# A change to a kernel

A Trainium2 kernel in raw Bass. Each change is traced through the code before it is run; then its result is given, and at the end why.

## The inputs

From the reference program:

~~~python
D_MODEL = 1024
BATCH = 1
SEQ = 2048
DEPTH = 1
DEC_BATCH = 1
DEC_SEQ = 64
PAST_LEN = 512
CHUNK = 64
D_MIX = D_MODEL
D_SSD = D_MIX // 2
P_SSD = 64
H_SSD = D_SSD // P_SSD
G_SSD = 2
HG_SSD = H_SSD // G_SSD
N_STATE = 64
CONV_W = 4
D_CONV = D_SSD + 2 * G_SSD * N_STATE
D_ATT = D_MIX - D_SSD
HD_ATT = 64
H_ATT = D_ATT // HD_ATT
Q_BLOCK = 128
D_IN = D_SSD + D_CONV + H_SSD + 3 * D_ATT + H_ATT
N_EGROUPS = 4
EXPERTS_PER_GROUP = 4
N_EXPERTS = N_EGROUPS * EXPERTS_PER_GROUP
TOP_K = 2
D_EXPERT = D_MODEL // 2
MOE_BLOCK = 256
EPS = 1e-6
NEG_BIG = -1e30
kernel_name = 'hymba_ssd_fox_hmoe_stream_step'
~~~

The reference program's inputs, by name, type and shape:

~~~text
x_prompt: float32 [1, 2048, 1024]
x_sample: float32 [1, 64, 1024]
c_prompt: float32 [1, 1024]
c_sample: float32 [1, 1024]
cache_k: float32 [1, 1, 512, 8, 64]
cache_v: float32 [1, 1, 512, 8, 64]
cache_logf: float32 [1, 1, 512, 8]
state_conv: float32 [1, 1, 3, 768]
state_ssm: float32 [1, 1, 8, 64, 64]
norm1_w: float32 [1, 1024]
w_ada: float32 [1, 1024, 6144]
b_ada: float32 [1, 6144]
w_in: float32 [1, 1024, 2832]
conv_w: float32 [1, 4, 768]
conv_b: float32 [1, 768]
dt_bias: float32 [1, 8]
a_log: float32 [1, 8]
d_skip: float32 [1, 8]
ssd_norm_w: float32 [1, 512]
f_bias: float32 [1, 8]
attn_norm_w: float32 [1, 512]
w_out: float32 [1, 1024, 1024]
norm2_w: float32 [1, 1024]
w_rg: float32 [1, 1024, 4]
b_rg: float32 [1, 4]
w_re: float32 [1, 4, 1024, 4]
b_re: float32 [1, 4, 4]
w_gate: float32 [1, 16, 1024, 512]
w_up: float32 [1, 16, 1024, 512]
w_down: float32 [1, 16, 512, 1024]
final_norm_w: float32 [1024]
w_ada_f: float32 [1024, 2048]
b_ada_f: float32 [2048]
~~~

## The kernel

This version passes the check below. Parts that the changes do not touch are left out, as marked.

~~~python
from contextlib import ExitStack
import concourse.bass as bass
from concourse import mybir
F32 = mybir.dt.float32
F32R = mybir.dt.float32r
I32 = mybir.dt.int32
U32 = mybir.dt.uint32
ACT = mybir.ActivationFunctionType
ALU = mybir.AluOpType
AX = mybir.AxisListType
P = 128
D = 1024
KD = D // P
# ... lines 14 to 17 left out
NT = NT_P + 1
# ... lines 19 to 21 left out
H = 8
HD = 64
NST = 64
# ... lines 25 to 35 left out
NG = 4
# ... lines 37 to 39 left out
R = NE + NG
# ... lines 41 to 50 left out
    def sem(name):
        handles.append(nc.alloc_semaphore(prefix + name))
        return handles[-1]
# ... lines 54 to 81 left out
        last = pe.matmul(out[q, :], c.c_pad[:, k, :], w[:, k - k0, :], start=k < 4, stop=k >= 4)
# ... lines 83 to 85 left out
        last = pe.matmul(out[:, 2 * j:2 * j + 2], both[:, j * P:(j + 1) * P], c.sel[:], start=True, stop=True)
# ... lines 87 to 91 left out
def modulation(nc, c, a, chunks, w_hi, w_lo):
    CH = MOD_CH
    NFIRST = 4
    with ExitStack() as ctx:
        sb = lambda n, s, d=F32: ctx.enter_context(nc.sbuf_tensor(n, s, d))
# ... lines 97 to 100 left out
        both = sb("both", [P, CH])
        sem = stage_semaphores(nc, ctx, "m_")
# ... lines 103 to 126 left out
        def _(act):
# ... lines 128 to 138 left out
            act.activation(c.neg_a[:], c.params[:, 2 * H:3 * H], ACT.Exp).then_inc(negA, 1)
# ... lines 140 to 143 left out
        def _(pe):
            pe.wait_ge(c_silu, 1)
            pe.transpose(ps[2][:, 0:16], srow[:], c.ident[0:16, 0:16])
            pe.transpose(ps[2][:, 128:128 + V_ALL], vrow[:], c.ident[0:V_ALL, 0:V_ALL]).then_inc(small_T, 1)
# ... lines 148 to 175 left out
def load_split_weights(ctx, nc, sem, tag, chunks, w_hi, w_lo, width):
# ... lines 177 to 188 left out
    def round_hi(act):
        for k in range(KD):
            act.wait_ge(loaded[k % RING], 16 * n_dma * (k // RING + 1))
            act.activation(w_hi[:, k, :], stage[:, k % RING, :], ACT.Copy).then_inc(rounded, 1)
    def take_lo(dve):
        for k in range(KD):
            dve.wait_ge(rounded, k + 1)
            dve.tensor_tensor(w_lo[:, k, :], stage[:, k % RING, :], w_hi[:, k, :].bitcast(F32), ALU.subtract).then_inc(split, 1)
# ... lines 197 to 202 left out
def ssd_weights(nc, ctx, a):
    rows = lambda k, lo, hi: a["w_in"][0][k * P:(k + 1) * P, lo:hi]
    chunks = [[(0, H, rows(k, CA, CA + H)), (H, DTF, rows(k, C_F, C_F + H)), (DTF, WA, rows(k, 0, CA))] for k in range(KD)]
    return chunks, [ctx.enter_context(nc.sbuf_tensor(n, [P, KD, WA], F32R)) for n in ("wa_hi", "wa_lo")]
def ssd_branch(nc, c, a, weights, qkv_weights):
    GW = WA // 3
    with ExitStack() as ctx:
        sb = lambda n, s, d=F32: ctx.enter_context(nc.sbuf_tensor(n, s, d))
        sem = stage_semaphores(nc, ctx, "a_")
        w_hi, w_lo = weights
# ... lines 213 to 215 left out
        h_hi, h_lo = sb("ah_hi", [P, KD, P], F32R), sb("ah_lo", [P, KD, P], F32R)
        zx = sb("zx", [P, WA])
        xraw = sb("xraw", [P, NC, CW - 1 + P])
        conv, xbc = sb("conv", [P, NC, P]), sb("xbc", [P, NC, P])
# ... lines 220 to 226 stand in the diff
        seg, mm = sb("seg", [P, H, P]), sb("mm", [P, H, P])
        y, yskip = sb("y", [P, DS]), sb("yskip", [P, DS])
        state, cdl = sb("state", [P, DS]), sb("cdl", [P, 4])
        ssm_rows, ssm0 = sb("ssm_rows", [P, 2, P]), sb("ssm0", [P, 2, P])
        pb = lambda n, w: ctx.enter_context(nc.psum_tensor(n, [P, w], F32))
        p_h, p_zx, p_xs, p_s, p_y = pb("p_h", 1024), pb("p_zx", 1536), pb("p_xs", 512), pb("p_s", 512), pb("p_y", 512)
        p_hv = p_h[:].rearrange("p (k t) -> p k t", t=P)
        p_acum, p_cb, p_lft = p_s[:, 0:2 * H], (p_s[:, 16:16 + P], p_y[:, P:2 * P]), p_s[0:H, 272:400]
        (x_loaded, ssq_ready, ms_ready, ln_ready, rs_ready, xn_ready, xT_done, h32_act, h32_dve, hhi_ready, hlo_ready,
         h_stored, proj_done, zx_ready, xbc_T, xraw_ready, zs_ready, conv_step, conv_ready, carried, xbc_ready, dt_step,
         dt_exp, dt_ln, dt_ready, lf_stored) = map(sem, (
# ... lines 238 to 252 stand in the diff
        def _(sp):
            sp.dma_start(x[:], a["x_prompt"][0, 0:P, :]).then_inc(x_loaded, 16)
            sp.sem_inc(y_stored, 16)
# ... lines 256 to 259 left out
            def load_x(i):
                sp.wait_ge(xn_ready, i)
                if isinstance(i, int) and i == LAST:
# ... lines 263 to 266 left out
            def step(i, nxt=True, front=True, back=True):
                if front:
                    sp.wait_ge(hlo_ready, i * 2 + 2)
                    flat = lambda t: t[:].rearrange("p k t -> p (k t)").bitcast(F32)
                    sp.dma_start(c.h_hi[bass.ds(i, 1)].rearrange("o p d -> (o p) d"), flat(h_hi)).then_inc(h_stored, 16)
                    sp.dma_start(c.h_lo[bass.ds(i, 1)].rearrange("o p d -> (o p) d"), flat(h_lo)).then_inc(h_stored, 16)
# ... lines 273 to 277 left out
                if front:
                    sp.wait_ge(dt_ready, i + 1)
                    if isinstance(i, int) and i == LAST:
# ... lines 281 to 290 left out
            for k in range(EARLY):
                qkv_weights.load(sp, k, wb_loaded)
# ... lines 293 to 298 left out
            sp.dma_start(a["conv_prompt"][0, 0], zx[P - CW + 1:P, DTF + DS:]).then_inc(conv_out, 16)
            sp.wait_ge(carried, LAST)
            with nc.allow_non_contiguous_dma(reason="three rows"):
# ... lines 302 to 307 stand in the diff
            step(NT, nxt=False, front=False)
            ssm_store(2, a["ssm_sample"])
            sp.wait_ge(conv_out, 32)
            sp.wait_ge(ssm_stored, 128)
            sp.wait_ge(y_stored, 16 * (NT + 1))
# ... lines 313 to 324 stand in the diff
            def project(i, g, back):
                if back:
                    pe.wait_ge(zx_ready, i * 3 - 2 + g)
                for k in range(KD):
# ... lines 329 to 331 left out
                    last = product3(pe, p_zx[:, g * 512:g * 512 + GW], h_hi[:, k, :], h_lo[:, k, :], w_hi[:, k, cols], w_lo[:, k, cols],
                                    k == 0, k == KD - 1)
                last.then_inc(proj_done, 1)
            def step(i, nxt=True, front=True, back=True):
                if front:
                    project(i, 0, back)
# ... lines 338 to 354 stand in the diff
                    last.then_inc(xs_T, 1)
                    pe.wait_ge(lft_ready, i)
                    pe.wait_ge(ein_step, i)
                    pe.transpose(p_y[:, 0:P], xbc[:, 4, :], c.ident[:])
                    pe.matmul(p_cb[1], xbc[NST:, 4, :], xbc[NST:, 5, :], start=True, stop=True)
                    pe.matmul(p_cb[0], xbc[0:NST, 4, :], xbc[0:NST, 5, :], start=True, stop=True).then_inc(btok_T, 1)
# ... lines 361 to 364 left out
                if back:
                    pe.wait_ge(m_ready, i)
                    pe.wait_ge(xdt_ready, i)
                    pe.wait_ge(xs_ready, i)
                    for hh in range(H):
                        cols = slice(hh * HD, (hh + 1) * HD)
                        last = pe.matmul(p_xs[:, cols], mm[:, hh, :], xdt[:, cols], start=True, stop=True)
                    last.then_inc(yd_done, 1)
                    pe.wait_ge(btok_ready, i)
                    pe.matmul(p_y[:], xbc[:, 5, :], state[:], start=True, stop=True).then_inc(yo_done, 1)
                    pe.wait_ge(xw_ready, i)
                    pe.wait_ge(lft_ready, i)
                    pe.matmul(p_s[:], b_tok[:], xw[:], start=True, stop=True).then_inc(sm_done, 1)
                if front:
                    pe.wait_ge(zx_ready, i * 3 + 3)
                    if nxt:
# ... lines 381 to 387 stand in the diff
            def ssm_out(tiles):
                pe.wait_ge(st_ready, tiles + 1)
                pe.wait_ge(y_ready, tiles + 1)
                for g in range(2):
                    for j in range(2):
                        at = (2 * g + j) * P
                        last = pe.transpose(p_y[:, at:at + P], state[:, at:at + P], c.ident[:])
# ... lines 395 to 403 left out
            for j in range(2):
                last = pe.transpose(p_xs[:, j * P:(j + 1) * P], ssm0[:, j, :], c.ident[:])
# ... lines 406 to 411 left out
        def _(act):
# ... lines 413 to 415 left out
            def scale(i):
# ... lines 417 to 419 left out
                act.activation(st[:, 3:4], st[:, 2:3], ACT.Exp, scale=-0.5).then_inc(rs_ready, 1)
            def modulate(i, group, first=False):
                act.wait_ge(xT_done, i + 2)
                for k in range(KD // 2):
                    last = act.activation(h32[:, k, :], p_hv[:, k, :], ACT.Identity, bias=c.mod_t[:, group, M_SH1 + k:M_SH1 + k + 1],
                                          scale=c.mod_t[:, group, M_SC1 + k:M_SC1 + k + 1])
                last.then_inc(h32_act, 1)
                if not first:
                    act.wait_ge(proj_done, i * 3 + 3)
                    act.wait_ge(h_stored, i * 32 + 32)
                act.wait_ge(h32_act, i + 2)
                act.activation(h_hi[:, 0:4, :], h32[:, 0:4, :], ACT.Copy).then_inc(hhi_ready, 1)
                act.wait_ge(h32_dve, i + 2)
                act.activation(h_hi[:, 4:8, :], h32[:, 4:8, :], ACT.Copy).then_inc(hhi_ready, 1)
            def step(i, nxt=True, front=True, back=True, group=0):
                if nxt:
                    square(i)
                if back:
# ... lines 438 to 441 left out
                    if not (isinstance(i, int) and i == 1):
                        act.wait_ge(yo_done, i - 1)
                    act.activation(xbc[:], conv[:], ACT.Silu).then_inc(xbc_ready, 1)
                    load_functions(nc, act, LN_EXP)
# ... lines 446 to 459 stand in the diff
                        if back and g == 0:
                            act.wait_ge(xbc_T, i)
                            act.wait_ge(dt_step, i * 9)
                            if isinstance(i, int) and i == LAST:
                                act.wait_ge(conv_out, 16)
                        act.activation(zx[:, g * GW:(g + 1) * GW], p_zx[:, g * 512:g * 512 + GW], ACT.Copy).then_inc(zx_ready, 1)
                        if g == 0:
                            act.wait_ge(dt_step, i * 9 + 3)
                            act.activation(t16[:, 3, :], t16[:, 2, :], ACT.Exp, scale=-1.0).then_inc(dt_exp, 1)
# ... lines 469 to 473 left out
                if front:
# ... lines 475 to 478 left out
                    act.activation(xraw[:, :, CW - 1:], p_hv[:, 0:NC, :], ACT.Copy).then_inc(xraw_ready, 1)
                    for q in range(NC):
                        last = act.activation(conv[:, q, :], p_hv[:, q, :], ACT.Identity, bias=c.vcol[:, V_CB + q:V_CB + q + 1],
                                              scale=c.vcol[:, V_CW + NC * (CW - 1) + q:V_CW + NC * (CW - 1) + q + 1])
                    last.then_inc(conv_first, 1)
# ... lines 484 to 504 left out
        def _(pool):
            heads = lambda t: t.rearrange("p (h d) -> p h d", d=HD)
            wide = lambda t: t.unsqueeze(2).to_broadcast([P, H, HD])
            def step(i):
                pool.wait_ge(xs_ready, i)
# ... lines 510 to 512 left out
                pool.wait_ge(e_ready, i)
                pool.wait_ge(st_ready, i)
                pool.tensor_tensor(heads(xw[:]), heads(xdt[:]), wide(e_out[:, 2 * H:]), ALU.mult).then_inc(xw_ready, 1)
# ... lines 516 to 518 left out
        def _(dve):
# ... lines 520 to 527 left out
            def modulate(i, group, first=False):
# ... lines 529 to 535 left out
                for half in range(2):
                    ks = slice(4 * half, 4 * half + 4)
                    dve.wait_ge(hhi_ready, i * 2 + 3 + half)
                    dve.tensor_tensor(h_lo[:, ks, :], h32[:, ks, :], h_hi[:, ks, :].bitcast(F32), ALU.subtract).then_inc(hlo_ready, 1)
            def step(i, nxt=True, front=True, back=True, group=0):
                if nxt and not back:
                    mean_square(i)
                if back:
                    dve.wait_ge(conv_first, i)
                    if isinstance(i, int) and i == NT:
# ... lines 546 to 557 left out
                    dve.tensor_copy(xraw[:, :, 0:CW - 1], xraw[:, :, P:P + CW - 1]).then_inc(carried, 1)
                    dve.wait_ge(s_done, i)
                    dve.tensor_copy(e_in[:, 0:2 * H], p_acum).then_inc(ein_step, 1)
# ... lines 561 to 571 stand in the diff
                    heads = lambda t: t.rearrange("p (h d) -> p h d", d=HD)
                    wide = lambda t: t.unsqueeze(2).to_broadcast([P, H, HD])
                    dve.wait_ge(xs_ready, i)
# ... lines 575 to 580 stand in the diff
                    last.then_inc(m_ready, 1)
                if front:
                    dve.wait_ge(zx_ready, i * 3 + 1)
# ... lines 584 to 595 left out
                    small(lambda: dve.scalar_tensor_tensor(out=t(6), in0=t(4), scalar=-1.0, in1=t(3), op0=ALU.add, op1=ALU.subtract))
# ... lines 597 to 599 left out
                    small(lambda: dve.tensor_tensor(t(9), t(5), t(8), ALU.subtract))
# ... lines 601 to 604 left out
                    rows = slice(0, P)
                    if isinstance(i, int) and i == LAST:
                        dve.memset(dt[DEC:P, :], 0.0)
# ... lines 608 to 614 stand in the diff
                    for part, (src, done) in enumerate(((p_y, yo_done), (p_xs, yd_done))):
                        dve.wait_ge(done, i)
                        if part == 0:
                            dve.wait_ge(y_stored, i * 16)
                            dve.tensor_tensor(heads(y[:]), heads(src[:]), wide(e_out[:, 0:H]), ALU.mult).then_inc(y_step, 1)
# ... lines 620 to 627 left out
                    for g in range(2):
                        rows = slice(g * NST, (g + 1) * NST)
                        last = dve.tensor_copy(cdl[rows, :], e_out[rows, H + 4 * g:H + 4 * g + 4])
                    last.then_inc(st_step, 1)
                    dve.wait_ge(st_step, i * 2 - 1)
                    for g in range(2):
                        rows = slice(g * NST, (g + 1) * NST)
                        sv = state[rows, g * 256:(g + 1) * 256].rearrange("p (h d) -> p h d", d=HD)
                        last = dve.tensor_tensor(sv, sv, cdl[rows, :].unsqueeze(2).to_broadcast([NST, 4, HD]), ALU.mult)
# ... lines 637 to 639 left out
                    for g in range(2):
                        rows = slice(g * NST, (g + 1) * NST)
                        sv = state[rows, g * 256:(g + 1) * 256]
                        last = dve.tensor_tensor(sv, sv, p_s[rows, g * 256:(g + 1) * 256], ALU.add)
# ... lines 644 to 649 stand in the diff
            normalize(-1, first=True)
            modulate(-1, 0, first=True)
            step(0, back=False)
# ... lines 653 to 661 left out
            for g in range(2):
                rows = slice(g * NST, (g + 1) * NST)
                last = dve.tensor_copy(state[rows, g * 256:(g + 1) * 256], p_xs[rows, 0:256])
            last.then_inc(ssm0_copied, 1)
            dve.wait_ge(ssm0_copied, 1)
            step(NT, nxt=False, front=False)
EARLY = 7
class QkvWeights:
# ... lines 670 to 684 stand in the diff
        return self.raw_early[:, k, :] if k < EARLY else self.raw_late[:, k - EARLY, :]
    def load(self, sp, k, done):
        sp.dma_start(self.raw(k), self.a["w_in"][0][k * P:(k + 1) * P, C_Q:C_Q + WB]).then_inc(done, 16)
    def load_h(self, sp, c, pair, tile, done, tiles=2):
        for dst, src in ((self.h_hi, c.h_hi), (self.h_lo, c.h_lo)):
            sp.dma_start(dst[:, pair, 0:tiles].bitcast(F32).rearrange("p t k m -> p t (k m)"),
                         src[tile:tile + tiles].rearrange("t p d -> p t d")).then_inc(done, 16)
def qkv_projection(nc, c, a, weights):
# ... lines 693 to 699 left out
    for n in range(NCH + 1):
# ... lines 701 to 704 left out
        tiles += [dict(n=n, tile=4 * n + t, pair=PAIRS[n][t // 2], slot=t % 2) for t in ORDER[n]]
    NU = len(units)
    banked = [u for u in range(NU) if units[u]["kind"] != "cache"]
    cached = [u for u in range(NU) if units[u]["kind"] == "cache"]
    refill = {}
# ... lines 710 to 716 stand in the diff
    def program():
        todo = list(acts)
        u = x = 0
# ... lines 720 to 735 left out
    with ExitStack() as ctx:
        sb = lambda n, s, d=F32: ctx.enter_context(nc.sbuf_tensor("b_" + n, s, d))
        sem = stage_semaphores(nc, ctx, "b_")
        w_hi, h_hi, h_lo = weights.hi, weights.h_hi, weights.h_lo
# ... lines 740 to 743 left out
        wa, both = sb("wa", [P, 2, KD // 2, CH]), sb("both", [P, CH])
# ... lines 745 to 748 left out
        h_loaded = [sem(f"h_loaded{i}") for i in range(3)]
        (unit_done, hi_ready, k32_ready, lo_ready, v_done, v_out, kr_done, kr_out, cache_loaded) = map(sem, (
# ... lines 751 to 754 left out
        half_done, mod_copied, mod_turned, mod_biased, mod_scaled, row_T, row_out, row_stored = map(sem, (
# ... lines 756 to 758 left out
        w_loaded, w_rounded, w_split, cl_loaded, cl_turned, ones_set, summed, f_rounded, f_split, f_turned, neg_out = map(sem, (
# ... lines 760 to 769 left out
        def width(u):
            return 512 if units[u]["kind"] == "cache" else pixel_width(units[u]["n"])
        def tokens(x):
# ... lines 773 to 780 stand in the diff
                sp.dma_start(cl[:, t, :], a["cache_logf"][0, 0, t * P:(t + 1) * P, :]).then_inc(cl_loaded, 16)
            weights.load_h(sp, c, 2, 6, h_loaded[2])
            sp.dma_start(k_rows[:], a["cache_k"][0, 0, 0:2 * P].rearrange("(t p) h d -> p t (h d)", p=P)).then_inc(cache_loaded, 16)
# ... lines 784 to 808 left out
            for what, n in program():
                if what == "unit":
                    store_unit(n)
                elif what == "v":
                    if n in refill:
                        pair, tile, count = refill[n]
# ... lines 815 to 845 left out
        def _(pe):
            seen = set()
            def unit(u):
                un = units[u]
                if un["kind"] == "cache":
# ... lines 851 to 855 left out
                    for j in range(4):
                        last = pe.transpose(p_k[t % 2][:, j * P:(j + 1) * P], src[:, t % 2, j * P:(j + 1) * P], c.ident[:])
                    last.then_inc(unit_done, 1)
                    return
# ... lines 860 to 866 stand in the diff
                if b >= NB:
                    pe.wait_ge(lo_ready, banked[b - NB] + 1)
                cols = slice(j * P, (j + 1) * P)
                if len(pairs) == 2:
                    out = p_u[b % NB][:].rearrange("p (a t m) -> p a t m", t=2, m=P)
                    pick = lambda h, k: h[:, pairs[0]:pairs[1] + 1:pairs[1] - pairs[0], :, k, :]
                else:
                    out = p_u[b % NB][:, 0:P]
                    pick = lambda h, k: h[:, pairs[0], 0, k, :]
                for k in range(KD):
                    if u == 0:
                        pe.wait_ge(w_split, k + 1)
                    last = product3(pe, out, w_hi[:, k, cols], weights.lo(k)[:, cols], pick(h_hi, k), pick(h_lo, k), k == 0, k == KD - 1)
                last.then_inc(unit_done, 1)
            def times_v(x):
# ... lines 882 to 884 left out
                for k in range(KD):
                    last = product3(pe, p_v[x % 2][:], h_hi[:, t["pair"], t["slot"], k, :], h_lo[:, t["pair"], t["slot"], k, :],
                                    w_hi[:, k, 8 * P:], weights.lo(k)[:, 8 * P:], k == 0, k == KD - 1)
# ... lines 888 to 899 left out
            for what, n in program():
# ... lines 901 to 928 left out
                elif what == "rows":
                    pe.wait_ge(mod_scaled, 4)
                    pe.transpose(p_mod[:, 0:P], c.mod_t[:].rearrange("p g j -> p (g j)"), c.ident[:]).then_inc(row_T, 1)
        @block.scalar
        def _(act):
            def unit(u):
# ... lines 935 to 940 left out
                if un["kind"] == "k":
# ... lines 942 to 946 left out
                    act.activation(k32[:, un["j"] - 4, 0:w], src, ACT.Copy).then_inc(k32_ready, 1)
                act.activation(hi[:, u % RING, 0:w], src, ACT.Copy, scale=HD ** -0.5 if un["kind"] == "q" else 1.0).then_inc(hi_ready, 1)
            def take_v(x):
# ... lines 950 to 954 left out
                act.activation(v[:, x % 2, :], p_v[x % 2][:], ACT.Copy).then_inc(v_out, 1)
            def take_k(x):
# ... lines 957 to 959 left out
                act.activation(k_rows[:, x % 2, :], p_k[x % 2][:], ACT.Copy).then_inc(kr_out, 1)
            for k in range(KD):
                if k >= EARLY:
                    act.wait_ge(w_loaded, 16 * (k - EARLY + 1))
                act.activation(w_hi[:, k, :], weights.raw(k), ACT.Copy).then_inc(w_rounded, 1)
# ... lines 965 to 972 left out
        def _(dve):
            dve.memset(f_ones, 1.0)
            dve.memset(both[0:H, :], 1.0).then_inc(ones_set, 1)
            for k in range(KD):
                dve.wait_ge(w_rounded, k + 1)
                dve.tensor_tensor(weights.lo(k), weights.raw(k), w_hi[:, k, :].bitcast(F32), ALU.subtract).then_inc(w_split, 1)
            dve.wait_ge(ones_set, 1)
            for what, n in program():
                if what == "cache_f":
                    dve.wait_ge(cl_turned, 1)
                elif what == "sum":
# ... lines 984 to 987 left out
                    ones = f_ones if n == 0 else both[0:H, 0:w]
                    dve.tensor_tensor_scan(F[:, lo_:hi_], ones, src, init, ALU.mult, ALU.add).then_inc(summed, 1)
# ... lines 990 to 994 left out
                    dve.scalar_tensor_tensor(out=f_lo[:, 0:w], in0=F[:, lo_:hi_], scalar=-1.0, in1=f_hi[:, 0:w].bitcast(F32),
                                             op0=ALU.mult, op1=ALU.subtract).then_inc(f_split, 1)
# ... lines 997 to 1000 left out
                elif what == "unit":
# ... lines 1002 to 1004 left out
                    dve.scalar_tensor_tensor(out=lo[:, n % RING, 0:w], in0=bank_of(n)[:, 0:w], scalar=HD ** -0.5 if un["kind"] == "q" else 1.0,
                                             in1=hi[:, n % RING, 0:w].bitcast(F32), op0=ALU.mult, op1=ALU.subtract).then_inc(lo_ready, 1)
# ... lines 1007 to 1021 left out
def attention(nc, c, a, out_weights):
# ... lines 1023 to 1026 left out
    NPS = 3
# ... lines 1028 to 1098 left out
    with ExitStack() as ctx:
        sb = lambda n, s, d=F32: ctx.enter_context(nc.sbuf_tensor("c_" + n, s, d))
        sem = stage_semaphores(nc, ctx, "c_")
# ... lines 1102 to 1108 left out
        ident_r, ones_r = sb("ident_r", [P, P], F32R), sb("ones_r", [P, P], F32R)
# ... lines 1110 to 1112 left out
        p_s = [ctx.enter_context(nc.psum_tensor(f"c_ps{i}", [P, 512], F32)) for i in range(NPS)]
# ... lines 1114 to 1119 left out
        (pool_consts, dve_consts, masks_ready, m_done, mx_done, nm_ready, dg_ready, row_done, row_ready, s_done, exp_done, pv_done, acc_done,
         odd_out, ot_out, sums_done, sums_out, or_T, rinv_ready, o_ready) = map(sem, (
# ... lines 1122 to 1133 left out
        def _(sp):
            raw = lambda t: t.bitcast(F32)
            def load_max(h, q, k, done):
                s = h % 2
                rows = slice(h * HD, (h + 1) * HD)
# ... lines 1139 to 1141 left out
            def load(h, q, k, tiles, done, past=True):
                s = h % 2
                rows = slice(h * HD, (h + 1) * HD)
# ... lines 1145 to 1164 left out
            for h in range(H):
                if h + 2 < H:
                    wait(sp, s_done, last_item[h])
# ... lines 1168 to 1200 left out
        def _(pe):
# ... lines 1202 to 1232 left out
            def scores(i):
# ... lines 1234 to 1258 left out
                pe.matmul(out[:, cols], k2[0:ROW + 1, s, kc], q2[0:ROW + 1, s, qc], start=False, stop=True).then_inc(s_done, 1)
# ... lines 1260 to 1268 left out
            def sums(ci):
# ... lines 1270 to 1272 left out
                pe.matmul(p_o[ci % 2][0:VW, 0:w], c.ones[:, 0:VW], acc[:, ci % 2, 0:w], start=True, stop=True).then_inc(sums_done, 1)
# ... lines 1274 to 1282 left out
            pe.wait_ge(masks_ready, 1)
# ... lines 1284 to 1297 left out
        def _(act):
# ... lines 1299 to 1301 left out
            act.activation(neg_qk_r[:], c.neg_qk[:], ACT.Copy).then_inc(masks_ready, 1)
            for what, n in program():
                if what == "scores":
                    it = items[n]
                    cols = columns(it)
                    wait(act, s_done, n)
                    wait(act, pv_done, n - RING)
                    wait(act, acc_done, n - RING)
                    act.activation(pr[:, n % RING, cols], p_s[n % NPS][:, cols], ACT.Exp,
                                   bias=c.neg_f[:, it["h"], it["key"]:it["key"] + 1]).then_inc(exp_done, 1)
                elif what == "times_v" and items[n]["last"]:
# ... lines 1313 to 1317 left out
                    act.activation(odd[:, ci % 2, first:w], p_o[ci % 2][HD:, first:w], ACT.Copy).then_inc(odd_out, 1)
                elif what == "sums":
# ... lines 1320 to 1322 left out
                    act.activation(ot[HD:, n % 2, 0:w], p_o[n % 2][HD:VW, 0:w], ACT.Copy).then_inc(sums_out, 1)
        @block.vector
        def _(dve):
            def reduce(x):
# ... lines 1327 to 1346 left out
                if x == rounds[ci]["pieces"][-1]:
# ... lines 1348 to 1350 left out
                    dve.tensor_tensor(dg[:, ci % 2, 0:k, :], c.ident[:].unsqueeze(1).to_broadcast([P, k, P]),
                                      nm[:, ci % 2, 0:k].bitcast(F32).unsqueeze(2).to_broadcast([P, k, P]), ALU.mult).then_inc(dg_ready, 1)
# ... lines 1353 to 1357 left out
            for what, n in program():
# ... lines 1359 to 1374 left out
                elif what == "finish":
# ... lines 1376 to 1383 left out
                    dve.tensor_tensor(orow[:, s, r["tile0"]:r["tile0"] + k, :], out[:, :, 0:HD],
                                      rinv[:, 0:k, :].to_broadcast([P, k, HD]), ALU.mult).then_inc(o_ready, 1)
class OutWeights:
    LOADS = 3 * KD
    def __init__(self, nc, ctx, a):
        self.a = a
        with nc.sbuf_tensor("d_w_lo", [P, KD, D], F32R, side="right") as self.lo:
# ... lines 1391 to 1402 left out
def output_projection(nc, c, a, out_weights, weights, router):
    with ExitStack() as ctx:
        sb = lambda n, s, d=F32: ctx.enter_context(nc.sbuf_tensor("d_" + n, s, d))
        sem = stage_semaphores(nc, ctx, "d_")
# ... lines 1407 to 1411 left out
        rows = sb("rows", [P, 2, 3, D])
# ... lines 1413 to 1419 left out
        (mix_loaded, small_loaded, ssq, ms, ln, rs, mixn_ready, mT_done, m32_act, m32_dve, hi_ready, lo_ready, prod_done,
         gated, x2_ready, x2_stored, ssq2, ms2, ln2, rs2, h2_scaled, h2_ready, h2_stored, hT_done, hT_act, hT_dve, lg_done, lg_out,
         lgT_done, lg_ready, x_zeroed, lg_turning) = map(sem, (
# ... lines 1423 to 1427 left out
        (empty_set, iotas, zeroed, spare_zeroed, early_loaded, scattered, route_step, sub_ready, e_ready, oh_ready, gap_ready, counted,
         counts_out, dest_ready) = map(sem, ("empty_set", "iotas", "zeroed", "spare_zeroed", "early_loaded", "scattered", "route_step", "sub_ready",
# ... lines 1430 to 1448 left out
        def _(sp):
# ... lines 1450 to 1459 left out
            def step(t, s, pair):
# ... lines 1461 to 1466 left out
                if t == 0:
                    sp.wait_ge(iotas, 1)
                    sp.dma_start(c.slot_tok.rearrange("(p b) o -> p (b o)", p=P), empty[:].rearrange("p b o -> p (b o)")).then_inc(zeroed, 16)
                    sp.dma_start(c.x2[TP:, :].rearrange("p (j d) -> p j d", d=P), c.zeros[:].unsqueeze(1).to_broadcast([P, KD, P])).then_inc(spare_zeroed, 16)
# ... lines 1471 to 1478 left out
            for g in range(2):
                for r, m in enumerate((M_G1, M_SC2, M_SH2)):
                    sp.dma_start(rows[:, g, r, :], mod_row(c, g, m)).then_inc(small_loaded, 16)
# ... lines 1482 to 1564 left out
        def _(act):
# ... lines 1566 to 1568 left out
            def root2(i):
# ... lines 1570 to 1572 left out
                act.activation(st[:, 11:12], st[:, 10:11], ACT.Exp, scale=-0.5).then_inc(rs2, 1)
# ... lines 1574 to 1579 left out
            def round_m(i, s):
                wait(act, prod_done, i * 2 - 2)
                act.wait_ge(m32_act, i + 1)
                act.activation(m_hi[:, s, 0:4, :], m32[:, 0:4, :], ACT.Copy).then_inc(hi_ready, 1)
                act.wait_ge(m32_dve, i + 1)
                act.activation(m_hi[:, s, 4:8, :], m32[:, 4:8, :], ACT.Copy).then_inc(hi_ready, 1)
            def scale(i):
# ... lines 1587 to 1594 left out
                act.activation(st[:, 6:8], st[:, 4:6], ACT.Exp, scale=-0.5).then_inc(rs, 1)
            def step(t, s, pair):
# ... lines 1597 to 1603 left out
                if is_tile(t - 2):
                    act.wait_ge(hT_done, t - 1)
                    act.activation(hT[:, 0:4, :], p_t[:, 0:512].rearrange("p (k t) -> p k t", t=P), ACT.Copy).then_inc(hT_act, 1)
# ... lines 1607 to 1614 left out
                if is_tile(t - 2):
                    act.wait_ge(lg_done, t - 1)
                    wait(act, lgT_done, t - 2)
                    act.activation(lgT[:], p_l[:, 0:P], ACT.Copy).then_inc(lg_out, 1)
                if t in (-2, -1):
                    for half in (t + 2,):
                        cols = slice(half * 512, (half + 1) * 512)
                        for k in range(KD):
                            act.activation(w_hi[:, k, cols], out_weights.raw[:, k, cols], ACT.Copy).then_inc(rounded, 1)
# ... lines 1624 to 1629 left out
        def _(dve):
# ... lines 1631 to 1636 left out
            def weigh(i, s):
# ... lines 1638 to 1642 left out
                for half in range(2):
                    ks = slice(4 * half, 4 * half + 4)
                    dve.wait_ge(hi_ready, i * 2 + 1 + half)
                    dve.tensor_tensor(m_lo[:, s, ks, :], m32[:, ks, :], m_hi[:, s, ks, :].bitcast(F32), ALU.subtract).then_inc(lo_ready, 1)
            def norm2(i):
# ... lines 1648 to 1651 left out
                dve.scalar_tensor_tensor(out=h2[:], in0=x2[:], scalar=st[:, 11:12], in1=rows[:, group, 1, :], op0=ALU.mult, op1=ALU.mult).then_inc(h2_scaled, 1)
                dve.wait_ge(h2_scaled, i + 1)
                dve.tensor_tensor(h2[:], h2[:], rows[:, group, 2, :], ALU.add).then_inc(h2_ready, 1)
# ... lines 1655 to 1663 left out
            def residual(i, s, pair):
                group = 1 if isinstance(i, int) and i == LAST else 0
                wait(dve, x2_stored, i * 16)
                for half in range(2):
                    cols = slice(half * 512, (half + 1) * 512)
                    dve.wait_ge(prod_done, i * 2 + 1 + half)
                    dve.tensor_tensor(x2[:, cols], p_o[:, cols], rows[:, group, 0, cols], ALU.mult).then_inc(gated, 1)
                dve.wait_ge(gated, i * 2 + 2)
                dve.wait_ge(x_loaded[s], pair * 16 + 16)
                dve.tensor_tensor(x2[:], x2[:], x[:, s, :], ALU.add).then_inc(x2_ready, 1)
            def step(t, s, pair):
# ... lines 1675 to 1689 left out
                if t in (-2, -1):
                    for half in (t + 2,):
                        cols = slice(half * 512, (half + 1) * 512)
                        for k in range(KD):
                            dve.wait_ge(rounded, half * KD + k + 1)
                            dve.tensor_tensor(w_lo[:, k, cols], out_weights.raw[:, k, cols], w_hi[:, k, cols].bitcast(F32), ALU.subtract).then_inc(split, 1)
# ... lines 1696 to 1703 left out
                for b in range(LASTB):
                    if t == FIRST[b] + 1:
                        dve.wait_ge(e_ready, b + 1)
# ... lines 1707 to 1722 left out
            dve.tensor_reduce(fold[:], c.ident[:].rearrange("p (q r) -> p r q", q=4)[:, 0:R, :], AX.X, ALU.add).then_inc(fold_ready, 1)
# ... lines 1724 to 1726 left out
            dve.wait_ge(e_ready, LASTB + 1)
# ... lines 1728 to 1732 left out
class Router:
# ... lines 1734 to 1736 left out
        sb = lambda n, s, d=F32: ctx.enter_context(nc.sbuf_tensor("r_" + n, s, d))
# ... lines 1738 to 1758 left out
    def subtract(self, dve, then, c, batch, done):
# ... lines 1760 to 1762 left out
        dve.tensor_tensor(short(self.g4), gl, col(0).unsqueeze(2).to_broadcast([P, n, NG]), ALU.subtract).then_inc(done, 1)
    def group_exp(self, act, c, batch, done):
        gl, el, short, col = self.parts(c, batch)
        act.activation(short(self.e4), short(self.g4), ACT.Exp).then_inc(done, 1)
    def choose(self, dve, then, c, batch, done):
# ... lines 1768 to 1779 left out
        four = lambda t: t.rearrange("p t (g e) -> p t g e", e=4)
        wide = lambda t: t.unsqueeze(3).to_broadcast([P, n, NG, 4])
        pick = (lambda t, x: t[:, x]) if n < NG else (lambda t, x: t[:, :, x])
# ... lines 1783 to 1796 left out
    def gap_exp(self, act, c, batch, done):
        gl, el, short, col = self.parts(c, batch)
        act.activation(col(6), col(5), ACT.Exp).then_inc(done, 1)
# ... lines 1800 to 1848 left out
        sb = lambda n, k, f: ctx.enter_context(nc.sbuf_tensor("x_raw_" + n, [P, k, f], F32))
# ... lines 1850 to 1855 left out
        sb = lambda n, k, f, d: ctx.enter_context(nc.sbuf_tensor("x_" + n, [P, k, f], d))
# ... lines 1857 to 1862 left out
def experts(nc, c, a, weights, router):
    KF = FE // P
    with ExitStack() as ctx:
        sb = lambda n, s, d=F32: ctx.enter_context(nc.sbuf_tensor("x_" + n, s, d))
        sem = stage_semaphores(nc, ctx, "e_")
        (raw_g, g_hi, g_lo, _, _), (raw_u, u_hi, u_lo, _, _), (raw_d, d_hi, d_lo, _, _) = weights.gate, weights.up, weights.down
        src, dst, wg = sb("src", [P, 1], I32), sb("dst", [P, 1], I32), sb("wg", [P, 2], I32)
        rows, gate2 = sb("rows", [P, D]), sb("gate2", [P, D])
# ... lines 1871 to 2171 left out
        sb = lambda n, s, d=F32: ctx.enter_context(nc.sbuf_tensor("z_" + n, s, d))
        sem = stage_semaphores(nc, ctx, "z_")
# ... lines 2174 to 2238 left out
def build(nc, a):
    c = Shared()
    with ExitStack() as ctx:
        sb = lambda n, s, d=F32: ctx.enter_context(nc.sbuf_tensor(n, s, d))
        dram = lambda n, s, d=F32: nc.dram_tensor(n, s, d).ap()
        c.ident, c.ones, c.zeros = sb("ident", [P, P]), sb("ones", [P, P]), sb("zeros", [P, P])
        c.tri, c.tri_strict = sb("tri", [P, P]), sb("tri_strict", [P, P])
        c.neg_ts, c.neg_qk = sb("neg_ts", [P, P]), sb("neg_qk", [P, P])
        c.sign = sb("sign", [P, 2 * H])
        c.params = sb("params", [P, 4 * H])
        c.neg_a = sb("neg_a", [P, H])
# ... lines 2250 to 2255 left out
        c.h_hi = dram("h_hi", [NT, P, D])
        c.h_lo = dram("h_lo", [NT, P, D])
# ... lines 2258 to 2264 left out
        with ExitStack() as keep:
            c.scratch = keep.enter_context(nc.sbuf_tensor("scratch", [P, TK], F32))
            c.logf_t = c.scratch[0:H, 0:TP]
            qkv_weights = QkvWeights(nc, keep, a)
# ... lines 2269 to 2282 left out
        with ExitStack() as held:
            weights = ExpertWeights(nc, held, a)
# ... lines 2285 to 2316 left out
~~~

## The check

Each version is built for the chip and then run in the instruction-level simulator with its race detector on. The run must end, and the outputs must be finite and agree with the reference within bounds. A version can fail by a data race, a semaphore race, a deadlock, NaN or inf, wrong values, a read of memory that it has not written, or a refusal by the build. The simulator fills memory that was never written with NaN and refuses most reads of bytes that still belong to an earlier tile.

## Change 1, to the kernel above

~~~diff
--- before.py
+++ after.py
@@ -220,7 +220,9 @@
         zs = sb("zs", [P, DS])
         t16 = sb("t16", [P, 10, 2 * H])
         lf = sb("lf", [P, H])
-        dt, dA = sb("dt", [P, H]), sb("dA", [P, H])
+        dt, dA = sb("dt", [P, H]), sb("dA", [P, 64])
+        pick, acT, neg_ac = sb("pick", [64, H], F32R), sb("acT", [64, P], F32R), sb("neg_ac", [P, H])
+        ident_r, mask_r = sb("a_ident_r", [P, P], F32R), sb("a_mask_r", [P, P], F32R)
         e_in, e_out = sb("e_in", [P, 3 * H]), sb("e_out", [P, 3 * H])
         xs, xdt, xw = sb("xs", [P, DS]), sb("xdt", [P, DS]), sb("xw", [P, DS])
         b_tok = sb("b_tok", [P, P])
@@ -238,15 +240,18 @@
             "x_loaded", "ssq_ready", "ms_ready", "ln_ready", "rs_ready", "xn_ready", "xT_done", "h32_act", "h32_dve",
             "hhi_ready", "hlo_ready", "h_stored", "proj_done", "zx_ready", "xbc_T", "xraw_ready", "zs_ready", "conv_step",
             "conv_ready", "carried", "xbc_ready", "dt_step", "dt_exp", "dt_ln", "dt_ready", "lf_stored"))
-        (xs_T, btok_T, s_done, at_done, xs_ready, btok_ready, ein_step, ein_ready, e_ready, seg_ready, decay_ready, m_ready,
+        (xs_T, btok_T, s_done, at_done, xs_ready, btok_ready, ein_step, ein_ready, e_ready, decay_ready, m_ready,
          xdt_ready, xw_ready, yd_done, yo_done, sm_done, y_step, y_ready, y_stored, st_step, st_ready, lft_ready) = map(sem, (
-            "xs_T", "btok_T", "s_done", "at_done", "xs_ready", "btok_ready", "ein_step", "ein_ready", "e_ready", "seg_ready",
+            "xs_T", "btok_T", "s_done", "at_done", "xs_ready", "btok_ready", "ein_step", "ein_ready", "e_ready",
             "decay_ready", "m_ready", "xdt_ready", "xw_ready", "yd_done", "yo_done", "sm_done", "y_step", "y_ready",
             "y_stored", "st_step", "st_ready", "lft_ready"))
         (x_zeroed, carry_zeroed, conv_out, conv_in, ssm_in, ssm_T, ssm_copied, ssm_stored, ssm0_T, ssm0_copied) = map(sem, (
             "x_zeroed", "carry_zeroed", "conv_out", "conv_in", "ssm_in", "ssm_T", "ssm_copied", "ssm_stored", "ssm0_T",
             "ssm0_copied"))
+        ac_done, ac_rounded, ac_split, neg_ac_ready, masks_ready = map(sem, ("ac_done", "ac_rounded", "ac_split", "neg_ac_ready", "masks_ready"))
+        p_ac = p_y[0:64, 256:384]
         skip_ready, wb_loaded, conv_first = sem("skip_ready"), sem("wb_loaded"), sem("conv_first")
+        qh_loaded = sem("qh_loaded")
         block = ctx.enter_context(nc.Block())
         LAST = NT - 1
         @block.sync
@@ -302,6 +307,10 @@
                 for q in range(NC):
                     sp.dma_start(xraw[:, q, 0:CW - 1], a["state_conv"][0, 0].rearrange("i (q p) -> q p i", p=P)[q]).then_inc(conv_in, 16)
             step(LAST, nxt=False)
+            sp.wait_ge(proj_done, 3 * NT)
+            sp.wait_ge(h_stored, 32 * 8)
+            for pair, tile in ((0, 0), (1, 2)):
+                qkv_weights.load_h(sp, c, pair, tile, qh_loaded)
             sp.wait_ge(zx_ready, 3 * LAST + 3)
             sp.dma_start(a["conv_sample"][0, 0], zx[DEC - CW + 1:DEC, DTF + DS:]).then_inc(conv_out, 16)
             ssm_store(1, a["ssm_prompt"])
@@ -313,12 +322,13 @@
             sp.wait_ge(h_stored, 32 * NT)
             sp.wait_ge(lf_stored, 16 * NT)
             sp.wait_ge(wb_loaded, 16 * EARLY)
+            sp.wait_ge(qh_loaded, 16 * 4)
         @block.tensor
         def _(pe):
             def turn_x(i, back):
                 pe.wait_ge(xn_ready, i + 2)
                 if back:
-                    pe.wait_ge(seg_ready, i)
+                    pe.wait_ge(decay_ready, i)
                 for k in range(KD):
                     last = pe.transpose(p_h[:, k * P:(k + 1) * P], xn[:, k * P:(k + 1) * P], c.ident[:])
                 last.then_inc(xT_done, 1)
@@ -338,17 +348,22 @@
                 if back:
                     pe.wait_ge(dt_ready, i)
                     pe.wait_ge(st_ready, i)
-                    pe.matmul(p_s[:, 0:H], c.tri[:], dA[:], start=True, stop=True)
-                    pe.matmul(p_s[:, H:2 * H], c.ones[:], dA[:], start=True, stop=True)
+                    pe.matmul(p_ac, dA[:], c.tri[:], start=True, stop=True).then_inc(ac_done, 1)
+                    pe.matmul(p_s[:, 0:H], c.tri[:], dA[:, 0:H], start=True, stop=True)
+                    pe.matmul(p_s[:, H:2 * H], c.ones[:], dA[:, 0:H], start=True, stop=True)
                     pe.transpose(p_lft, lf[:], c.ident[:]).then_inc(s_done, 1)
-                    pe.wait_ge(conv_first, i)
-                    for hh in range(H):
-                        last = pe.matmul(p_h[:, hh * P:(hh + 1) * P], dA[:, hh:hh + 1].to_broadcast([P, P]), c.tri[:],
-                                         start=True, stop=True)
-                    last.then_inc(at_done, 1)
                 if front:
                     project(i, 1, back)
                 if back:
+                    pe.wait_ge(conv_first, i)
+                    pe.wait_ge(masks_ready, 1)
+                    pe.wait_ge(ac_split, i)
+                    for b in range(2):
+                        four = slice(b * 512, b * 512 + 512)
+                        pe.matmul(p_h[:, four].rearrange("p (h t) -> p h t", t=P), ident_r[:], mask_r[:].unsqueeze(1).to_broadcast([P, 4, P]), start=True, stop=False)
+                        for hh in range(4 * b, 4 * b + 4):
+                            last = pe.matmul(p_h[:, hh * P:(hh + 1) * P], pick[:, hh:hh + 1].to_broadcast([64, P]), acT[:], start=False, stop=hh % 4 == 3)
+                    last.then_inc(at_done, 1)
                     pe.wait_ge(xbc_ready, i)
                     for q in range(4):
                         last = pe.transpose(p_xs[:, q * P:(q + 1) * P], xbc[:, q, :], c.ident[:])
@@ -381,7 +396,7 @@
                         pe.wait_ge(h32_act, i + 2)
                         pe.wait_ge(h32_dve, i + 2)
                     elif back:
-                        pe.wait_ge(seg_ready, i)
+                        pe.wait_ge(decay_ready, i)
                     for q in range(NC):
                         last = pe.transpose(p_h[:, q * P:(q + 1) * P], zx[:, DTF + DS + q * P:DTF + DS + (q + 1) * P], c.ident[:])
                     last.then_inc(xbc_T, 1)
@@ -446,14 +461,21 @@
                 if nxt:
                     scale(i)
                 if back:
+                    act.wait_ge(ac_done, i)
+                    act.activation(acT[:], p_ac, ACT.Copy).then_inc(ac_rounded, 1)
+                    act.wait_ge(ein_ready, i)
+                    act.activation(e_out[:], e_in[:], ACT.Exp).then_inc(e_ready, 1)
+                    act.wait_ge(neg_ac_ready, i)
+                    act.wait_ge(at_done, i)
+                    if not (isinstance(i, int) and i == 1):
+                        act.wait_ge(m_ready, i - 1)
+                    for hh in range(H):
+                        last = act.activation(seg[:, hh, :], p_h[:, hh * P:(hh + 1) * P], ACT.Exp, bias=neg_ac[:, hh:hh + 1])
+                    last.then_inc(decay_ready, 1)
                     act.wait_ge(xs_T, i)
                     act.activation(xs[:], p_xs[:], ACT.Copy).then_inc(xs_ready, 1)
                     act.wait_ge(btok_T, i)
                     act.activation(b_tok[:], p_y[:, 0:P], ACT.Copy).then_inc(btok_ready, 1)
-                    act.wait_ge(ein_ready, i)
-                    act.activation(e_out[:], e_in[:], ACT.Exp).then_inc(e_ready, 1)
-                    act.wait_ge(seg_ready, i)
-                    act.activation(seg[:], seg[:], ACT.Exp).then_inc(decay_ready, 1)
                 if front:
                     for g in range(3):
                         act.wait_ge(proj_done, i * 3 + 1 + g)
@@ -561,11 +583,11 @@
                     dve.tensor_copy(c.logf_t[:, bass.ds(i * P - P, P)], p_lft).then_inc(lft_ready, 1)
                     dve.wait_ge(ein_step, i)
                     dve.tensor_tensor(e_in[:, 2 * H:], e_in[:, H:2 * H], e_in[:, 0:H], ALU.subtract).then_inc(ein_ready, 1)
-                    dve.wait_ge(at_done, i)
-                    for hh in range(H):
-                        last = dve.scalar_tensor_tensor(out=seg[:, hh, :], in0=p_h[:, hh * P:(hh + 1) * P], scalar=e_in[:, hh:hh + 1],
-                                                        in1=c.neg_ts[:], op0=ALU.subtract, op1=ALU.add)
-                    last.then_inc(seg_ready, 1)
+                    if not (isinstance(i, int) and i == 1):
+                        dve.wait_ge(decay_ready, i - 1)
+                    dve.tensor_scalar(neg_ac[:], e_in[:, 0:H], -1.0, None, ALU.mult).then_inc(neg_ac_ready, 1)
+                    dve.wait_ge(ac_rounded, i)
+                    dve.tensor_tensor(acT[32:64, :], p_ac[32:64, :], acT[32:64, :].bitcast(F32), ALU.subtract).then_inc(ac_split, 1)
                 if nxt:
                     normalize(i)
                 if back:
@@ -575,6 +597,7 @@
                     dve.tensor_tensor(heads(xdt[:]), heads(xs[:]), wide(dt[:]), ALU.mult).then_inc(xdt_ready, 1)
                     dve.wait_ge(btok_T, i)
                     dve.wait_ge(decay_ready, i)
+                    dve.wait_ge(btok_ready, i)
                     for g in range(2):
                         last = dve.tensor_tensor(mm[:, 4 * g:4 * g + 4, :], seg[:, 4 * g:4 * g + 4, :],
                                                  p_cb[g].unsqueeze(1).to_broadcast([P, 4, P]), ALU.mult)
@@ -608,7 +631,8 @@
                         dve.memset(dA[DEC:P, :], 0.0)
                         rows = slice(0, DEC)
                     dve.tensor_copy(dt[rows, :], t(0)[rows, 0:H])
-                    dve.tensor_tensor(dA[rows, :], t(0)[rows, 0:H], c.neg_a[rows, :], ALU.mult).then_inc(dt_ready, 1)
+                    dve.tensor_tensor(dA[rows, 0:H], t(0)[rows, 0:H], c.neg_a[rows, :], ALU.mult)
+                    dve.tensor_tensor(dA[rows, 32:32 + H], t(0)[rows, 0:H], c.neg_a[rows, :], ALU.mult).then_inc(dt_ready, 1)
                 if nxt:
                     modulate(i, group)
                 if back:
@@ -644,6 +668,10 @@
                     last.then_inc(st_ready, 1)
             dve.memset(xraw[:, :, 0:CW - 1], 0.0).then_inc(conv_step, 1)
             dve.memset(state[:], 0.0).then_inc(st_ready, 1)
+            dve.memset(dA[:], 0.0)
+            dve.tensor_tensor(pick[:], c.ident[0:64, 0:H], c.ident[0:64, 32:32 + H], ALU.add)
+            dve.tensor_copy(ident_r[:], c.ident[:])
+            dve.tensor_copy(mask_r[:], c.neg_ts[:]).then_inc(masks_ready, 1)
             dve.sem_inc(y_ready, 1)
             dve.wait_ge(conv_step, 1)
             mean_square(-1)
@@ -670,15 +698,17 @@
     def __init__(self, nc, ctx, a):
         self.a = a
         self.raw_early, self.lo_early = self.overlay(nc, ctx, "early", EARLY)
+        with nc.sbuf_tensor("b_h_hi", [P, 3, 2, KD, P], F32R) as self.h_hi, nc.sbuf_tensor("b_h_lo", [P, 3, 2, KD, P], F32R) as self.h_lo:
+            pass
     def overlay(self, nc, ctx, name, slices):
         with nc.sbuf_tensor(f"wb_raw_{name}", [P, slices, WB], F32) as raw:
             pass
         return raw, ctx.enter_context(nc.sbuf_tensor(f"wb_lo_{name}", [P, slices, WB], F32R))
     def complete(self, nc, ctx):
         sb = lambda n, s: ctx.enter_context(nc.sbuf_tensor(n, s, F32R))
+        self.h_place = ctx.enter_context(nc.sbuf_tensor("b_h_place", [P, 2, 3, 2, KD, P], F32))
         self.hi = sb("wb_hi", [P, KD, WB])
         self.raw_late, self.lo_late = self.overlay(nc, ctx, "late", KD - EARLY)
-        self.h_hi, self.h_lo = sb("b_h_hi", [P, 3, 2, KD, P]), sb("b_h_lo", [P, 3, 2, KD, P])
     def lo(self, k):
         return self.lo_early[:, k, :] if k < EARLY else self.lo_late[:, k - EARLY, :]
     def raw(self, k):
@@ -710,7 +740,7 @@
     for n, pair, tile, count in ((0, 0, 4, 2), (0, 1, 8, 2), (1, 2, 10, 2), (1, 0, 12, 2), (2, 1, 14, 2), (2, 2, 16, 1)):
         last = max(x for x, t in enumerate(tiles) if t["n"] == n and t["pair"] == pair)
         refill[last] = (pair, tile, count)
-    arrived = {(0, 0): 1, (0, 1): 1, (1, 2): 1, (1, 0): 2, (2, 1): 2, (2, 2): 2, (3, 0): 3, (3, 1): 3, (4, 2): 3}
+    arrived = {(0, 0): 0, (0, 1): 0, (1, 2): 1, (1, 0): 1, (2, 1): 1, (2, 2): 2, (3, 0): 2, (3, 1): 2, (4, 2): 3}
     sums = [(0, SEQ), (TP, TK), (SEQ, TP)]
     early_acts = {0: [("cache_f", 0), ("sum", 0)], 1: [("sum", 1)], 2: [("sum", 2)], 3: [("turn_f", 0)]}
     acts = [(what, n) for n in range(4, 16) for what in ("first", "second", "turn")] + [("rows", 0)]
@@ -773,8 +803,6 @@
             return P if tiles[x]["n"] < NCH else DEC
         @block.sync
         def _(sp):
-            weights.load_h(sp, c, 0, 0, h_loaded[0])
-            weights.load_h(sp, c, 1, 2, h_loaded[1])
             for k in range(EARLY, KD):
                 weights.load(sp, k, w_loaded)
             for t in range(PAST // P):
@@ -860,7 +888,7 @@
                 n, j = un["n"], un["j"]
                 pairs = PAIRS[n]
                 for pair in pairs:
-                    if (n, pair) not in seen:
+                    if arrived[n, pair] and (n, pair) not in seen:
                         pe.wait_ge(h_loaded[pair], 32 * arrived[n, pair])
                     seen.add((n, pair))
                 b = banked.index(u)
~~~

### Trace

1. Hunks in order.
 - Allocations: `dA` widens to [P, 64]. New are `pick`, `acT`, `neg_ac`, `ident_r`, `mask_r`.
 - Semaphores: `seg_ready` goes. `ac_done`, `ac_rounded`, `ac_split`, `neg_ac_ready`, `masks_ready`, `qh_loaded` arrive. `p_ac = p_y[0:64, 256:384]`.
 - sync: after `step(LAST)` come waits on `proj_done` and `h_stored`, four h loads, and a closing wait on `qh_loaded`.
 - tensor: `turn_x` and the xbc turn wait `decay_ready`. There is a new `p_ac` matmul, and the `p_h` group moves after `project(i, 1)`.
 - scalar: rounds `acT`, takes `e_out` earlier, and writes `seg` from `p_h` with bias `neg_ac`.
 - vector: `neg_ac`, the low half of `acT`, a `btok_ready` wait, two `dA` writes, start-up constants.
 - QkvWeights: h tensors laid over freed space, then `h_place`. `arrived` is renumbered, two loads go, and the zero wait is skipped.

2. Algebra. `dA` columns 0:8 and 32:40 hold the same values, and the others hold zero from `dve.memset(dA[:], 0.0)`. So `p_ac` rows 0:8 and 32:40 both hold the running sum by token. ACT rounds all 64 rows into `acT`. DVE replaces rows 32:64 by value minus rounded. `pick[k, h]` is 1 at k = h and k = 32 + h, so its matmul gives hi + lo of head h on every partition. The first matmul of each bank puts `ident_r.T @ mask_r` there. The exponent then gets `neg_ts + ac[t] - ac[s]`, as before, so the values agree.

3. Accumulation flags. Per bank, one `start=True` matmul covers all 512 columns, then four `start=False` matmuls add on 128 columns each. The Trainium skill's PSUM page states that a first matmul clears the bank's bits and sets those it writes, so the four accumulate. No second group opens in either bank. 512 fp32 is one bank.

4. Operand legality. `acT[32:64]` is read with `p_ac[32:64]`, one PSUM and one SBUF input, and both start at 32. The two inputs of `pick` start at partition 0. F32R operands are produced by a copy, add or subtract into F32R tiles. A zero-step stationary operand existed with `dA`; here it is F32R, and nothing printed forbids it.

5. Does a write of `dA` in front i overtake its readers? PE reads `dA` in the `p_ac` matmul and the two `p_s` matmuls, then increments `s_done`. DVE executes `dve.wait_ge(s_done, i)` before the front part. The removed `at_done` wait is not needed, since the `p_h` group now reads `acT`. For LAST, `memset(dA[DEC:P, :])` clears all 64 columns. Closed.

6. `acT` reuse: ACT writes it in step i+1 after `ac_done` i+1, which PE issues after the group of step i, and matmuls complete in program order. ACT itself waited `at_done` i. DVE's subtract waits `ac_rounded` i, and PE waits `ac_split` i. Closed for i = 1, 2 and 17.

7. `seg` and `neg_ac`. ACT overwrites `seg` after `m_ready >= i - 1`, skipped at i = 1 where no reader exists. DVE overwrites `neg_ac` after `decay_ready >= i - 1`. `neg_ac` reads `e_in` after `dve.wait_ge(ein_step, i)`.

8. `e_out` is now written before the waits on `xs_T` and `btok_T`. Its old readers are DVE (y, `cdl`) and Pool (`xw`). ACT waits `ein_ready` i, which DVE raises after all of its step i-1. Pool's read ends at `xw_ready` i-1, which PE awaits before `sm_done`, ahead of `ac_done` i. ACT waits `ac_done` i. Ordered.

9. `p_h`. The group waits `conv_first` i, so ACT's reads of the xbc turn are over. `turn_x` waits `decay_ready` i, the end of ACT's read. In the no-next case the xbc turn waits the same.

10. Bank of `p_y`. In step i, `p_ac` is written after `st_ready` i. PE itself waited `btok_ready` i-1 and `m_ready` i-1, and DVE's read of `p_y` for y precedes the state add. ACT reads `p_ac`, then DVE after `ac_rounded`. PE's next `p_y` write follows `ac_split`. The later pair, ACT's `b_tok` copy and DVE's `mm` read of `p_cb[1]`, is separated by `dve.wait_ge(btok_ready, i)`. Closed inside the loop.

11. After `ssm_out(LAST)`, `p_y` holds four state transposes that another engine copies to `ssm_rows`. In step NT the first `p_y` write used to follow `xbc_ready`, `lft_ready` and `ein_step`; now it follows only `dt_ready` and `st_ready` of NT, besides unseen waits. `st_ready` NT was already met in `ssm_out`. What guards this is `ssm_copied` in lines 395 to 403 or 406 to 411, left out. So the printed lines neither close it nor show a fault; it remains a risk.

12. Deadlock trace, i = 1. PE raises `ac_done` and `s_done`. ACT rounds. DVE raises `ein_ready`, `neg_ac_ready` and, after `ac_rounded`, `ac_split`. PE finishes `project(1, 1)`, whose wait is `zx_ready >= 2` from step 0, then the group. ACT raises `decay_ready`, then takes `xs_T` and `btok_T`, which PE reaches without waiting on ACT's later work. DVE's `xs_ready` wait follows. No cycle is seen; a middle trip adds only i-1 counts.

13. h loads. `proj_done` reaches 3 * 17 = 51, and step NT does not project. GW = WA/3, with WA = 512 + 768 plus two 8-wide parts = 1296, so `wa_hi` takes 8 * 1296 * 4 = 41472 bytes. `h_hi` and `h_lo` take 24576 each. Pairs 0 and 1 occupy 0..16384 and 24576..40960. If the ssd weights are allocated next after `QkvWeights` (lines left out), these lie wholly in `wa_hi`, dead by then.

14. `sp.wait_ge(h_stored, 32 * 8)`: could later DMAs fill the count? ACT waits `h_stored >= i * 32 + 32` before rewriting `h_hi`, so by the store of tile 16 the count is at least 512, and tiles 0 to 3 have landed. `qh_loaded` ends at 64 and is awaited in full.

15. `complete` allocates `h_place` (49152 bytes) first, on the same freed base, so nothing else lands on the loaded bytes. `h_loaded[0]` and `[1]` now start at the refills: (1,0) 1, (2,1) 1, (3,0) 2, (3,1) 2. Pair 2 keeps its load, so 1, 2, 3 stay. Consistent with `refill`.

16. Weighing. SBUF growth in the ssd stage is near 2 KiB, and the total cannot be formed. The riskiest new access is the early `p_ac` write into `p_y`. In the loop it is closed by `pe.wait_ge(st_ready, i)` with PE's own earlier waits; at step NT it hangs on unseen lines. If it fails, a data race would come first. The forecast is a pass.

Verdict before the run: it passes the check (chance of passing: 70 in 100).

### Result

The version passed the check.

## Why change 1 passed

A near version failed with a data race:

~~~text
PsumBankConflict: PSUM bank conflict (core 0): DVE READ(p_y) and the earlier Activation READ(p_y) both use PSUM bank 7, partitions 0-31, and nothing orders them: the earlier instruction is Activation instruction #69 and engine DVE is only synchronized with Activation instructions through #68.
Prior Instruction I-1132 : ACT Activation wait:S[a_btok_T]>=R[Activation_Activation___fori_1086_i_snap_1089] out=[dt.float32@b_tok_set:[[128, 128], [1, 128]]] in=[dt.float32@p_y_set:[[512, 128], [1, 128]], 0, 1, 0] func=ActivationFunctionType.Copy  update:S[a_btok_ready]++1
[cut]
~~~

From that version to this one:

~~~diff
--- before.py
+++ after.py
@@ -598,4 +598,5 @@
                     dve.wait_ge(btok_T, i)
                     dve.wait_ge(decay_ready, i)
+                    dve.wait_ge(btok_ready, i)
                     for g in range(2):
                         last = dve.tensor_tensor(mm[:, 4 * g:4 * g + 4, :], seg[:, 4 * g:4 * g + 4, :],
~~~

The easiest place to break was PSUM bank 7. `b_tok` is copied by ACT from `p_y[:, 0:P]`, and DVE reads `p_cb[1]`, which is `p_y[:, P:2 * P]`: disjoint columns of one bank.

In the kernel before the change, ACT made the `b_tok` copy ahead of the Exp that raised `decay_ready`, on the same in-order queue. So `dve.wait_ge(decay_ready, i)` also covered the copy. The change moves that Exp ahead of the copies, so `decay_ready` says nothing of `b_tok` any more. `btok_T` only shows that PE has finished, and `xs_ready` that the copy before it has.

The near version lacks `dve.wait_ge(btok_ready, i)`. Its message names the ACT Copy from `p_y` into `b_tok` as Activation #69, with DVE synchronized only through #68, which is likely the `xs` copy. The DVE read is then likely the `mm` multiply.

The deciding rule, in the message and on the Trainium skill's PSUM page, is that two engines may not use one bank and quadrant unordered, reads against reads included. The page reports wrong data on the chip for such reads; this kernel was not run there.

The trace in hindsight. The forecast was right. Step 10 decided it: it names the `b_tok` copy and the read of `p_cb[1]` as the pair, and closes it with `dve.wait_ge(btok_ready, i)`, the one line by which the near version differs. It does not mention that `decay_ready` did this work before the move. Step 16 ranks the early `p_ac` write as riskier, on unseen lines.

Recounted: 41472, 24576 and 49152 bytes, `proj_done` 51, `h_stored` 512 and `qh_loaded` 64 all hold.

Steps 11 and 13 rest on left-out lines: the guard on `p_y` after `ssm_out`, and the place of the ssd weights. The pass settles both doubts for the simulator; the guarding lines remain unprinted.

To carry over. When an instruction whose semaphore another engine waits on is moved earlier in its queue, list the neighbours that the wait had covered by queue order. Any that shares a PSUM bank and quadrant with the waiter's next access, even read against read in other columns, must still be covered by some wait.
